# A change to a kernel

A Trainium2 kernel in raw Bass. Each change is traced through the code before it is run; then its result is given, and at the end why.

## The inputs

From the reference program:

~~~python
D_MODEL = 1024
BATCH = 1
SEQ = 512
DEPTH = 4
N_MIXERS = 3
EXPAND = 2
D_INNER = EXPAND * D_MODEL
POOL_WINDOWS = (2, 4, 8, 16)
N_POOL_GROUPS = len(POOL_WINDOWS)
POOL_GROUP = D_INNER // N_POOL_GROUPS
CONV_WIDTH = 3
N_HEADS = 16
QK_NOPE_DIM = 128
QK_ROPE_DIM = 64
V_HEAD_DIM = D_INNER // N_HEADS
Q_LORA_RANK = 384
KV_LORA_RANK = 256
MLA_IN_DIM = Q_LORA_RANK + KV_LORA_RANK + QK_ROPE_DIM + D_INNER
ATTN_SCALE = (QK_NOPE_DIM + QK_ROPE_DIM) ** -0.5
ROPE_BASE = 10000.0
Q_BLOCK = 128
NORM_EPS = 1e-6
MAX_POS_OFFSET = 1024
N_POOL = (DEPTH + 2) // 3
N_CONV = (DEPTH + 1) // 3
N_MLA = DEPTH // 3
DEPTH_2 = 2
CHUNK = 64
EPS = 1e-6
ROPE_THETA = 10000.0
SB_HEAD_DIM = 64
SB_WIDTH = D_MODEL // 2
SB_HEADS = SB_WIDTH // SB_HEAD_DIM
DF_HEAD_DIM = 64
DF_WIDTH = D_MODEL - SB_WIDTH
DF_HEADS = DF_WIDTH // (2 * DF_HEAD_DIM)
MIX_WIDTH = SB_WIDTH + DF_WIDTH
PROJ_WIDTH = 3 * SB_WIDTH + 3 * DF_WIDTH
D_FF = 4 * D_MODEL
_drawn_inputs = setup_inputs
def setup_inputs(seed=0):
    out = dict(first_inputs(seed))
    for name, value in second_inputs(seed + 1).items():
        if name != "x":
            out[name + "_2"] = value
    return out
def setup_inputs(seed=0):
    import zlib
    import numpy as np
    out = dict(_drawn_inputs(seed))
    spreads = {}
    factors = {'pool_scale': 3.173,
     'mla_norm': 8.0,
     'mla_q_norm': 8.0,
     'mla_kv_norm': 8.0,
     'attn_norm_2': 4.046,
     'subln_norm_2': 7.638,
     'lam_q2_2': 8.0,
     'mlp_norm_2': 3.677,
     'final_norm_2': 2.827}
    for name, (base, spread) in spreads.items():
        noise = np.random.default_rng([zlib.crc32(name.encode()), seed]).standard_normal(out[name].shape)
        drawn = base * np.exp(spread * noise) if base else spread * noise
        out[name] = __import__('jax').numpy.asarray(drawn.astype(out[name].dtype))
    for name, factor in factors.items():
        out[name] = (out[name] * factor).astype(out[name].dtype)
    return out
~~~

## The kernel

This version passes the check below. Parts that the changes do not touch are left out, as marked.

~~~python
import itertools
import math
from contextlib import ExitStack
import numpy as np
import concourse.bass as bass
from concourse import mybir
F32 = mybir.dt.float32
F32R = mybir.dt.float32r
I32 = mybir.dt.int32
ALU = mybir.AluOpType
ACT = mybir.ActivationFunctionType
AXX = mybir.AxisListType.X
S = 512
NT = 8
WN = 1024
NRAW = 4
NSPLIT = 3
LOOK = 2
# ... lines 19 to 38 left out
NVEC = _at
C_ID, C_ONE, C_CAUS, C_CHUNK, C_INV, C_CNT, C_SGN, C_EPS = (
    0, 128, 256, 384, 512, 513, 513 + 64, 513 + 65)
NCONST = 513 + 66
KOFF = (0, 512, 896, 1152)
# ... lines 44 to 57 left out
TURN_BANKS = (2, 3, 4, 5, 6, 7, 0, 1)
BACK_BANKS = (4, 5, 6, 7, 2, 3, 4, 5)
# ... lines 60 to 65 stand in the diff
WEIGHT_OF = {"Q1": "A11", "W5": "S1", "Q6": "S2", "Q2": "A12", "Q7": "S3", "Q3": "S4", "Q4": "A22"}
CHAIN_OF = {"Q1": "A", "W5": "C", "Q6": "A", "Q2": "B", "Q7": "A", "Q3": "C", "Q4": "A"}
CHAIN_BEFORE = {"Q6": "Q1", "Q7": "Q6", "Q4": "Q7", "Q3": "W5"}
CHAIN_LAST = ("Q2", "Q3", "Q4")
POST = {"Q1": (0, 0, 1), "W5": (1, 1, -1), "Q6": (0, 1, 1), "Q2": (0, 0, 1), "Q7": (1, 1, -1), "Q3": (0, 1, 1),
        "Q4": (1, 0, -1)}
# ... lines 72 to 78 stand in the diff
    def said(self, *a, **k):
        return self
# ... lines 81 to 85 left out
        self.do = handle
        self.sems = sems
        self.past = {}
    def wait_ge(self, name, value):
        if value > self.past.get(name, 0):
            self.past[name] = value
            self.do.wait_ge(self.sems[name], value)
class Counts:
# ... lines 94 to 98 left out
    def mark(self, name, *results, by=1):
        self.total[name] += by
        for r in results:
            assert r not in self.value or r[0] in ("accfree", "wfree", "stored"), r
            self.value[r] = (name, self.total[name])
        return self.sems[name], by
    def at(self, *result):
        if self.known is None:
# ... lines 107 to 115 stand in the diff
        flips.append((len(units), on))
    def out_units(name, w, rb, first=0):
# ... lines 118 to 127 left out
            if g % 2:
                out_units(f"po{j}", D[f"pool_out{j}"], g // 2)
# ... lines 130 to 138 stand in the diff
    add(("kr",), D["mla_lat"][:, 5120:5632], 512, True)
    for i in range(3):
# ... lines 141 to 182 left out
    for n, u in enumerate(units):
        on = False
        for at, now in flips:
# ... lines 186 to 194 stand in the diff
        i = next(count) % 4 if i is None else i
        table[key] = (i, last[i])
        last[i] = key
    def several(keys):
        for key in keys:
# ... lines 200 to 215 left out
    for i2 in range(8):
# ... lines 217 to 238 left out
        for key, i in (
                (("pj", l, "sq", 0), 0), (("pj", l, "sk", 0), 1), (("sw", l, "dq", 0), 2), (("t1", l, "dq", 0), 3),
                (("sw", l, "dk", 0), 0), (("t1", l, "dk", 0), 1), (("pj", l, "sq", 1), 2), (("sw", l, "dk", 1), 3),
                (("t1", l, "dk", 1), 0), (("pj", l, "sk", 1), 1), (("sw", l, "dk", 2), 2), (("sw", l, "dq", 1), 3),
                (("t1", l, "dk", 2), 1), (("t1", l, "dq", 1), 0), (("sw", l, "dq", 2), 2), (("rs", l, 0), 3),
                (("rt", "df", l, 0), 0), (("sw", l, "dq", 3), 1), (("t1", l, "dq", 2), 0), (("t1", l, "dq", 3), 3),
# ... lines 245 to 256 left out
def program(nc, D, out):
    ctx = ExitStack()
    with ctx:
        def sb(name, cols, dt=F32, parts=128):
            return ctx.enter_context(nc.sbuf_tensor(name, [parts, cols], dt))
        x = [sb(f"x{i}", S) for i in range(8)]
        XH = [sb(f"xh{i}", S, F32R) for i in range(8)]
        XL = [sb(f"xl{i}", S, F32R) for i in range(8)]
        YH = [sb(f"yh{i}", S, F32R) for i in range(8)]
        YL = [sb(f"yl{i}", S, F32R) for i in range(8)]
        g_at = nc.sbuf_base
        G = [sb(f"g{i}", S, F32R) for i in range(20)]
        sets_at = nc.sbuf_base
# ... lines 270 to 272 left out
        def over(name, cols, at, dt=F32):
            return nc.alloc_sbuf_tensor_at(name, [128, cols], dt, offset=at)
# ... lines 275 to 277 left out
        RB = {"A11": over("a11", 2048, g_at + 16384), "A12": over("a12", 2048, g_at + 24576),
              "A21": over("a21", 2048, sets_at + 20480), "A22": over("a22", 2048, sets_at + 28672),
# ... lines 280 to 286 stand in the diff
        R = sb("r", S)
        OB = sb("ob", S)
        ACC = sb("acc", S)
        COS = sb("cos", S)
        SIN = sb("sin", S)
        const = sb("const", NCONST)
        vec = sb("vec", NVEC)
        onesr = sb("onesr", 128, F32R)
        trir = sb("trir", 128, F32R)
        identr = sb("identr", 128, F32R)
        hidden = sb("hidden", 128, F32R)
# ... lines 298 to 304 stand in the diff
        ident = const[:, C_ID:C_ID + 128]
        ones = const[:, C_ONE:C_ONE + 128]
# ... lines 307 to 310 left out
        def vcol(name, i):
            return vec[:, VEC[name] + i:VEC[name] + i + 1]
        def sc(base, i, n=1):
            return small[:, base + i:base + i + n]
        def temp(*key):
            n = temps[key][0]
            return TF[n][:, PAD:PAD + S]
        def shifted(key, d):
            return TF[temps[key][0]][:, PAD - d:PAD + S - d]
        place = {}
        def ps(*key):
            return PS[place.get(key, 0)]
# ... lines 323 to 338 left out
        CD, CR2 = X1[:, 0:S], X1[:, S:2 * S]
# ... lines 340 to 342 left out
        CV = (S1[:, 0:S], S1[:, S:2 * S])
        CB = (S2[:, 0:S], S2[:, S:2 * S])
        R1 = SETS[1][0][:, 0:S]
        LAM, GS = small[:, 60:61], small[:, 61:62]
        def linit(l):
            return 0.8 - 0.6 * math.exp(-0.3 * l)
        def sum_parts(use):
# ... lines 350 to 355 stand in the diff
            return raw[slots[n][0]], ("raw", n)
        def zblock(half, tb):
# ... lines 358 to 364 left out
        def pe_program(handle, c):
# ... lines 366 to 369 left out
            def use(i, key):
                if ring[1][i] is not None:
                    pe.wait_ge(*at("psfree", *ring[1][i]))
# ... lines 373 to 375 left out
            def bank(*key):
                i = ring[0].pop(0)
                ring[0].append(i)
                return use(i, key)
            def unit_ready(n):
                pe.wait_ge(*at("wlo", n))
                return WH[n % NSPLIT], WL[n % NSPLIT]
            def mm3(o, lh, ll, rh_, rl_, start, stop):
                pe.do.matmul(o, lh, rh_, start=start, stop=False)
                pe.do.matmul(o, lh, rl_, start=False, stop=False)
                return pe.do.matmul(o, ll, rh_, start=False, stop=stop)
            def mm3_on(o, lh, ll, rh_, rl_, stop):
                pe.do.matmul(o, lh, rh_, start=False, stop=False, skip_group_check=True)
                pe.do.matmul(o, lh, rl_, start=False, stop=False, skip_group_check=True)
                return pe.do.matmul(o, ll, rh_, start=False, stop=stop, skip_group_check=True)
            def gemm8(key, h, l, ready=None, norm=None):
                n = unit[key]
                wh, wl = unit_ready(n)
# ... lines 394 to 404 left out
            def out_proj(name, rb, first=0):
                for m in range(first, 8):
                    gemm8((name, rb, m), YH, YL, (lambda k: ("yl", name, rb, k)) if m == first else None)
# ... lines 408 to 473 left out
            def pool_layer(j, st):
                for g in range(4):
# ... lines 476 to 482 left out
                    for i2 in range(2):
                        n = unit["grp", j, g, i2]
                        wh, wl = unit_ready(n)
                        for ii in range(2):
                            b = bank("grp", j, g, 2 * i2 + ii)
                            for k in range(4):
# ... lines 489 to 491 left out
                                gh, gl = G[(g % 2) * 8 + k], G[(g % 2) * 8 + 4 + k]
                                mm = mm3(b[:, :], wh[:, cc], wl[:, cc], gh[:, :], gl[:, :], k == 0, k == 3)
# ... lines 494 to 502 stand in the diff
                        xgemm(1, "cz", i)
                    if i2 % 4 == 3:
                        out_proj("co", i2 // 4)
            def turn_probs(src, key):
                for kbs, k0, n in TP:
# ... lines 508 to 514 left out
                    mm.then_inc(*mark("group", ("mm", "tp") + key + (kbs[0],)))
# ... lines 516 to 521 left out
            def mla_layer():
                def q_up(key, n, cols):
                    wh, wl = unit_ready(n)
# ... lines 525 to 529 left out
                def k_up(h, n, c0):
                    wh, wl = unit_ready(n)
# ... lines 532 to 983 left out
        def own_temp(e, at, *key):
            before = temps[key][1]
            if before is not None:
                e.wait_ge(*at("tfree", *before))
            return temp(*key)
        QUARTERS = ((0, 32), (32, 0), (64, 96), (96, 64))
        def act_program(handle, c):
# ... lines 991 to 1010 left out
            def taking(*key):
                weights(unit[key] + LOOK)
            def high(dst, src, need, done, scale=None):
                act.wait_ge(*at(*need))
                if scale is None:
                    act.do.activation(dst, src, ACT.Copy).then_inc(*mark("act", done))
                else:
                    act.do.activation(dst, src, ACT.Copy, scale=scale).then_inc(*mark("act", done))
# ... lines 1019 to 1067 left out
            def out_proj(name, rb, done=None, first=0):
                for m in range(first, 8):
                    taking(name, rb, m)
                    if done:
                        done(m)
            def y_high(name, rb, k, src, need, rows=slice(0, 128), done=None):
                if rb:
                    act.wait_ge(*at("mm", name, rb - 1, 7))
                high(YH[k][rows, :], src, need, done or ("yh", name, rb, k))
            def pool_layer(j, st, done):
                for g in range(4):
                    for i in range(4):
# ... lines 1080 to 1085 left out
                        if g > 1:
                            act.wait_ge(*at("mm", "grp", j, g - 2, 3))
                        pooled = temp("B2" if g % 2 == 0 else "B1", j, g, i)
                        high(G[(g % 2) * 8 + i][:, :], pooled, ("pooled", j, g, i), ("gh", j, g, i))
                    for i in range(4):
                        weights(unit["z", j, g, i] + 3)
                        act.wait_ge(*at("zr", j, g, i))
                        act.do.activation(PZ[i], PZ[i], ACT.Silu).then_inc(*mark("act", ("zs", j, g, i)))
# ... lines 1094 to 1099 left out
            def sines():
                for dst, nm in ((SIN, "sin"), (COS, "cos")):
# ... lines 1102 to 1128 stand in the diff
                key = (l, name, k) if name else (l, k)
                for qd, o in QUARTERS:
                    a = act.do.activation(sw[qd:qd + 32, :], src[o:o + 32, :], ACT.Copy)
                a.then_inc(*mark("act", ("sw",) + key))
            def turn_high(dst, key, need, before=None):
                if before:
                    act.wait_ge(*at(*before))
# ... lines 1136 to 1291 left out
                        act.do.activation(R[:, :], ps("rb")[:, :], ACT.Copy).then_inc(
                            *mark("act", ("rstd", 6), ("psfree", "rb")))
# ... lines 1294 to 1313 left out
                    swap(l, nm, h, ps(nm, l, h), ("mm", nm, l, h))
# ... lines 1315 to 1547 left out
                def t_high(q, k):
                    high(TT[k][:, 0:1024], TS[:, :], ("tsum", q, k), ("tth", q, k))
# ... lines 1550 to 1630 left out
        def dve_program(handle, c):
# ... lines 1632 to 1634 left out
            def mine():
                return "dve", c.total["dve"]
            def weights(n):
                while made[0] <= min(n, len(units) - 1):
                    k = made[0]
                    made[0] += 1
                    _, ncol, dup, on_pool = units[k]
# ... lines 1642 to 1655 left out
            def taking(*key):
                weights(unit[key] + LOOK)
            def low(dst, src, h, need, *done):
                dve.wait_ge(*at(*need))
                dve.do.tensor_tensor(dst, src, f(h), ALU.subtract).then_inc(*mark("dve", *done))
# ... lines 1661 to 1663 left out
            def recip_root(use, dst):
# ... lines 1665 to 1667 left out
                dve.wait_ge(*at("root", use))
                dve.do.reciprocal(dst, temp(*rt_key(use))).then_inc(
# ... lines 1670 to 1673 left out
            def scaled(dst, st, key, *done):
                dve.wait_ge(*at("mm", *key))
                dve.wait_ge(*at("rstd", st))
                dve.do.tensor_tensor(dst, ps(*key)[:, :], R[:, :], ALU.mult).then_inc(
                    *mark("dve", ("psfree",) + key, *done))
            def x_low(st, m):
                low_scaled(XL[m][:, :], x[m][:, :], XH[m][:, :], vcol(NORMS[st], m), ("xh", st, m), ("xl", st, m))
            def add_out(m, key, *done):
# ... lines 1682 to 1691 stand in the diff
                        low_scaled(XL[m][:, :], x[m][:, :], XH[m][:, :], vcol("attn_norm0", m), ("xh", 4, m),
                                   ("xl", 4, m))
            def load():
                weights(0)
                dve.wait_ge(*at("vec"))
# ... lines 1697 to 1701 left out
                dve.wait_ge(*at("const"))
# ... lines 1703 to 1705 left out
                dve.do.tensor_scalar(hidden[:, :], m_before, 1.0, -NEG, ALU.subtract, ALU.mult).then_inc(
                    *mark("dve", ("ones",)))
            def pool_layer(j, st, out_st):
                sc_name = f"pool_scale{j}"
                for g in range(4):
                    w = 2 ** (g + 1)
                    for i in range(4):
# ... lines 1713 to 1722 left out
                        for d in range(g + 1):
                            dst = (names[d % 2],) + key
# ... lines 1725 to 1747 left out
                    for i2 in range(2):
                        taking("grp", j, g, i2)
                        for i in (2 * i2, 2 * i2 + 1):
                            key = (j, g, i)
                            t = own_temp(dve, at, "gy", *key)
                            dve.wait_ge(*at("mm", "grp", *key))
                            dve.wait_ge(*at("zs", *key))
                            dve.do.scalar_tensor_tensor(t, ps("grp", *key)[:, :], vcol(sc_name, 4 * g + i), PZ[i],
                                                        ALU.mult, ALU.mult).then_inc(
                                *mark("dve", ("gy",) + key, ("psfree", "grp") + key))
                            yi = (g % 2) * 4 + i
                            low(YL[yi][:, :], t, YH[yi][:, :], ("yh", f"po{j}", g // 2, yi),
                                ("yl", f"po{j}", g // 2, yi), ("tfree", "gy") + key)
# ... lines 1761 to 1773 stand in the diff
                            *mark("dve", ("psfree", "cc", i)))
                        taking("ch", i)
                        t = own_temp(dve, at, "ch", i)
                        dve.wait_ge(*at("mm", "ch", i))
# ... lines 1778 to 1791 stand in the diff
                            dve.wait_ge(*at("czy", i - 2))
                        dve.do.tensor_tensor(CB[i % 2], ps("cb", i)[:, :], CV[i % 2], ALU.mult).then_inc(
                            *mark("dve", ("cb", i), ("psfree", "cb", i)))
# ... lines 1795 to 1810 stand in the diff
                    dve.wait_ge(*at(*n))
                dve.do.tensor_tensor(t1, src, COS[:, :], ALU.mult).then_inc(*mark("dve", ("ta",) + key, *done))
# ... lines 1813 to 1830 left out
            def positions():
                dve.wait_ge(*at("pos"))
                dve.do.tensor_copy(OB[:, :], POS.bitcast(I32)).then_inc(*mark("dve"))
                dve.wait_ge(*mine())
                dve.do.tensor_scalar(OB[:, :], OB[:, :], const[:, C_INV:C_INV + 1], None, ALU.mult).then_inc(*mark("dve"))
            def angle(nm, r, turn, back):
                dve.wait_ge(*mine())
                dve.do.tensor_scalar(TURNS, OB[:, :], 1.0 / TWO_PI, turn, ALU.mult, ALU.add).then_inc(*mark("dve"))
                dve.wait_ge(*mine())
                dve.do.tensor_scalar(TURNS, TURNS, MAGIC, None, ALU.add).then_inc(*mark("dve"))
                dve.wait_ge(*mine())
                dve.do.tensor_scalar(TURNS, TURNS, MAGIC, None, ALU.subtract).then_inc(*mark("dve"))
                for src, step in ((OB[:, :], C1), (r, C2), (r, C3)):
                    dve.wait_ge(*mine())
                    dve.do.scalar_tensor_tensor(r, TURNS, -step, src, ALU.mult, ALU.add).then_inc(*mark("dve"))
                if back:
                    dve.wait_ge(*mine())
                    dve.do.tensor_scalar(r, r, back, None, ALU.add).then_inc(*mark("dve"))
                dve.wait_ge(*mine())
                dve.do.tensor_scalar(r, r, PI_LO, -PI_LO, ALU.min, ALU.max).then_inc(*mark("dve", ("angle", nm)))
# ... lines 1851 to 1904 left out
                def gate(h):
                    scaled(Z3[h % 3], 2, ("mz", h), ("mz", h))
# ... lines 1907 to 2086 left out
                        dve.do.tensor_tensor(SA[:, k0:k0 + n], SL[:, k0:k0 + n], ps("sb", l, h, kbs[0])[:, 0:n],
                                             ALU.subtract).then_inc(
                            *mark("dve", ("logw", l, h, kbs[0]), ("psfree", "sb", l, h, kbs[0])))
# ... lines 2090 to 2312 left out
                def t_low(q, k):
                    low(TT[k][:, 1024:2048], TS[:, :], TT[k][:, 0:1024], ("tth", q, k), ("ttl", q, k))
# ... lines 2315 to 2429 left out
        def pool_program(handle, c):
# ... lines 2431 to 2433 left out
            def mine():
                return "pool", c.total["pool"]
# ... lines 2436 to 2456 left out
            def taking(*key):
                weights(unit[key] + LOOK)
# ... lines 2459 to 2468 left out
            def turn(key, *done):
                sw, t1 = temp("sw", *key), temp("t1", *key)
# ... lines 2471 to 2475 left out
            def out_proj(name, rb, st=None, first=0):
                for m in range(first, 8):
                    taking(name, rb, m)
                    if st is not None and m:
                        add_square(st, m)
                        if st == 4:
                            pool.wait_ge(*at("sq2", m))
                            pool.wait_ge(*at("obsq", m - 1))
                            pool.do.tensor_tensor(OB[:, :], OB[:, :], temp("sq2", m), ALU.add).then_inc(
                                *mark("pool", ("obsq", m), ("tfree", "sq2", m)))
            def pool_layer(j, st):
                for g in range(4):
                    for i in range(4):
                        taking("u", j, g, i)
                    for i in range(4):
                        taking("z", j, g, i)
# ... lines 2492 to 2514 stand in the diff
                        pool.wait_ge(*at("rec", "m", h, base))
                        for i, qb in enumerate(qbs):
# ... lines 2517 to 2649 left out
            second_layer(1)
        def sp_program(handle, c):
            sp = Engine(handle, sems)
# ... lines 2653 to 2667 stand in the diff
                    if q % 4:
                        sp.wait_ge(*at("wlo", unit["zq", q - 1, "W5", kk]))
                        sp.wait_ge(*at("wsrc", q - 1, "S2", kk))
                    else:
                        sp.wait_ge(*at("mm", "pv", q // 4, "d", 3))
                    sp.do.dma_start(RB["S1"][:, kk * 1024:kk * 1024 + 1024], D["ff2t"][q, 1, 0, kk]).then_inc(
                        *mark(f"ff2base{kk}", ("wbase", q, kk), by=16))
                    for name, half, rows in PIECES:
                        if q % 4:
                            if name in ("A11", "A12"):
                                sp.wait_ge(*at("wsrc", q - 1, "S4", kk))
                            sp.wait_ge(*at("wlo", unit["zq", q - 1, {"A11": "Q6", "A12": "Q3", "A21": "Q7",
                                                                     "A22": "Q4"}[name], kk]))
                        else:
                            sp.wait_ge(*at("mm", "ss", q // 4, 7, 0))
                            sp.wait_ge(*at("mm", "pv", q // 4, "d", 3))
                        sp.do.dma_start(RB[name][:, kk * 1024:kk * 1024 + 1024], D["ff2t"][q, half, rows, kk]).then_inc(
# ... lines 2685 to 2830 left out
    lam = np.stack([np.concatenate([i["lam_q1_2"][l], i["lam_k1_2"][l], i["lam_q2_2"][l], i["lam_k2_2"][l]])
                    for l in range(2)])
# ... lines 2833 to 2841 left out
    arrays, D = {}, {}
# ... lines 2843 to 2845 left out
        D[name] = nc.dram_tensor(f"in_{name}", a.shape, _mybir.dt.from_np(a.dtype), kind="ExternalInput").ap()
# ... lines 2847 to 2850 left out
~~~

## The check

Each version is built for the chip and then run in the instruction-level simulator with its race detector on. The run must end, and the outputs must be finite and agree with the reference within bounds. A version can fail by a data race, a semaphore race, a deadlock, NaN or inf, wrong values, a read of memory that it has not written, or a refusal by the build. The simulator fills memory that was never written with NaN and refuses most reads of bytes that still belong to an earlier tile. The race detector takes semaphore waits and drains, with what follows from them, as order. Queue order serves between TensorE's matmuls and transposes, except in the row-tile case below; on another engine it does not order a compute instruction's write after an earlier compute instruction's read, whatever the distance. It also counts as data races, when nothing orders them, two engines on one PSUM bank and 32-partition quadrant, reads included; two matmuls from different row tiles of one tiling mode into one bank and quadrant; and two Pool instructions in which different Q7 cores both read or both write the same 16 partitions, the cores being counted from each operand's start partition. A wait on an engine's compute instruction covers its earlier compute instructions. Most reads of SBUF or PSUM bytes last written under another tensor's name are refused, padding included.

## Change 1, to the kernel above

~~~diff
--- before.py
+++ after.py
@@ -60,6 +60,9 @@
 SUMS_SPLIT = (1, 2, 3, 5, 7)
 NORM_AT = 5
 LAST_ROWS = (1, 0, 4, 2, 3, 5, 7, 6)
+CONV_BLOCKS = (2, 3, 4, 5, 6, 8, 9, 10, 11, 12, 13, 14)
+CONV_PAIRS = ((16, 32), (0, 48))
+CONV_PARTS = (("Q1", "Q2"), ("Q6", "W5"), ("Q7", "Q3"), ("Q4",))
 FF_ORDER = (0, 4, 1, 5, 2, 6, 3, 7)
 PRODUCTS = ("Q1", "Q2", "Q6", "W5", "Q7", "Q3", "Q4")
 PIECES = (("A11", 0, 0), ("A21", 1, 0), ("A12", 0, 1), ("A22", 1, 1))
@@ -72,7 +75,7 @@
 POST_BEFORE = {"Q2": "Q1", "Q7": "W5", "Q3": "Q6"}
 ROWS_Y = {"Q1": (0, 0), "Q2": (4, 0), "Q3": (4, 256)}
 ROWS_T = {"W5": 0, "Q6": 1, "Q7": 2, "Q4": 3}
-SEMS = ("xin0", "xin1", "xin2", "xin3", "xin4", "xin5", "xin6", "xin7", "consts", "vec", "raw0", "raw1", "raw2", "raw3", "pos", "lam", "cos", "sin", "fn", "out",
+SEMS = ("xin0", "xin1", "xin2", "xin3", "xin4", "xin5", "xin6", "xin7", "consts", "vec", "raw0", "raw1", "raw2", "raw3", "raw4", "raw5", "pos", "lam", "cos", "sin", "fn", "out",
         "ff2A110", "ff2A111", "ff2A120", "ff2A121", "ff2A210", "ff2A211", "ff2A220", "ff2A221",
         "ff2base0", "ff2base1", "ff2S10", "ff2S11", "ff2S30", "ff2S31", "group", "whi", "wlo", "wlop", "act", "dve", "pool")
 class Quiet:
@@ -107,9 +110,11 @@
             return "act", 0
         return self.known[result]
 def unit_table(D):
-    units, index, lows = [], {}, False
-    def add(key, src, ncol, dup=False):
+    units, index, loads, wide, narrow = [], {}, [], [], []
+    def add(key, src, ncol, dup=False, load=True):
         index[key] = len(units)
+        if load and not isinstance(src, tuple):
+            loads.append(len(units))
         units.append([src, ncol, dup])
     flips = []
     def low(on):
@@ -130,9 +135,21 @@
     pool_units(0)
     for i2 in range(8):
         for i in (2 * i2, 2 * i2 + 1):
+            if i in CONV_BLOCKS:
+                for j in range(4):
+                    for p, (first, second) in enumerate(CONV_PAIRS):
+                        part = (D["conv_in"][0, first + i], ("S", i, p, 0), ("S", i, p, 1),
+                                D["conv_in"][0, second + i])[j]
+                        add(("cp", i, p, j), part, 512 if j == 3 else 1024, load=j == 0)
+                if i == CONV_BLOCKS[1]:
+                    wide.append(len(loads))
+                loads.extend(index["cp", i, p, j] for p, j in ((0, 0), (1, 0), (0, 3), (1, 3)) if j == 3)
+                continue
             for off, nm in ((16, "cc"), (32, "ch"), (0, "cb"), (48, "cz")):
                 add((nm, i), D["conv_in"][0, off + i], 1024)
         if i2 % 4 == 3:
+            if i2 == 7:
+                narrow.append(len(loads))
             out_units("co", D["conv_out"], i2 // 4)
     for i in (3, 4):
         add(("lat", i), D["mla_lat"][:, i * 1024:(i + 1) * 1024], 1024)
@@ -186,9 +203,17 @@
             if at + (0 if now else 0) <= max(n - LOOK, 0):
                 on = now
         u.append(on)
-    loaded = [n for n, u in enumerate(units) if not isinstance(u[0], tuple)]
-    slots = {n: (i % NRAW, loaded[i - NRAW] if i >= NRAW else None) for i, n in enumerate(loaded)}
-    return units, index, slots
+    queue, holder, slots = list(range(NRAW)), {}, {}
+    for i, n in enumerate(loads):
+        if i in wide:
+            queue = [NRAW, NRAW + 1] + queue
+        if i in narrow:
+            queue = [q for q in queue if q < NRAW]
+        q = queue.pop(0)
+        queue.append(q)
+        slots[n] = q, holder.get(q)
+        holder[q] = n
+    return units, index, slots, loads
 def temp_table():
     table, last, count = {}, [None] * 4, itertools.count()
     def add(key, i=None):
@@ -280,7 +305,10 @@
               "S1": over("wsum1", 2048, g_at + 32768)}
         RB["S2"], RB["S3"], RB["S4"] = RB["A11"], RB["A21"], RB["A12"]
         TS = over("tsum", 1024, sets_at + 36864)
-        raw = [sb(f"raw{i}", WN) for i in range(NRAW)]
+        TC = [over(f"tc{k}", 2048, g_at + 8192 * k, F32R) for k in range(4)]
+        SW = [over("sw0", 2048, g_at + 32768), over("sw1", 2048, sets_at + 30720)]
+        RX = [over(f"rx{k}", 1024, sets_at + 10240 + 4096 * k) for k in range(2)]
+        raw = [sb(f"raw{i}", WN) for i in range(NRAW)] + RX
         WH = [sb(f"wh{i}", WN, F32R) for i in range(NSPLIT)]
         WL = [sb(f"wl{i}", WN, F32R) for i in range(NSPLIT)]
         TF = [sb(f"t{i}", S + PAD) for i in range(4)]
@@ -298,7 +326,9 @@
         small = sb("small", 64)
         PS = [ctx.enter_context(nc.psum_tensor(f"ps{i}", [128, S], F32)) for i in range(8)]
         sems = {n: ctx.enter_context(nc.semaphore(f"s_{n}")) for n in SEMS}
-        units, unit, slots = unit_table(D)
+        units, unit, slots, loads = unit_table(D)
+        conv_first = {unit["cp", i, p, 0]: (i, p) for i in CONV_BLOCKS for p in range(2)}
+        conv_last = {unit["cp", i, p, 3] for i in CONV_BLOCKS for p in range(2)}
         temps = temp_table()
         def f(ap):
             return ap.bitcast(F32)
@@ -350,6 +380,11 @@
             return (PTH[:, 0:S], PTL[:, 0:S]) if use in (2, 5, 7) else (DFH[:, 0:S], DFL[:, 0:S])
         def weight_source(n):
             src, ncol = units[n][0:2]
+            if n in conv_last:
+                return raw[slots[n][0]][:, 512:1024], ("raw", n)
+            if isinstance(src, tuple) and src[0] == "S":
+                _, i, p, half = src
+                return SW[p][:, half * 1024:half * 1024 + 1024], ("ws", i, p, half)
             if isinstance(src, tuple):
                 q, name, kk = src
                 return RB[WEIGHT_OF[name]][:, kk * 1024:kk * 1024 + 1024], ("wsrc", q, WEIGHT_OF[name], kk)
@@ -494,9 +529,49 @@
                             mm.then_inc(*mark("group", ("mm", "grp", j, g, 2 * i2 + ii), ("wfree", n)))
                     if g % 2:
                         out_proj(f"po{j}", g // 2)
+            def conv_part(i, p, j):
+                n = unit["cp", i, p, j]
+                wh, wl = unit_ready(n)
+                if j == 0:
+                    bank("cA", i, p)
+                    bank("cB", i, p)
+                for c, name in enumerate(CONV_PARTS[j]):
+                    chain = CHAIN_OF[name]
+                    o = ps("cA", i, p)[:, 0:256] if chain == "A" else ps("cB", i, p)[:, 256 * "BC".index(chain):
+                                                                                  256 * "BC".index(chain) + 256]
+                    if name == "Q6":
+                        pe.wait_ge(*at("ca1", i, p))
+                    if name == "Q7":
+                        pe.wait_ge(*at("ca2", i, p))
+                    if name == "Q3":
+                        pe.wait_ge(*at("cc1", i, p))
+                    if name == "Q4":
+                        pe.wait_ge(*at("ca3", i, p))
+                    for k in range(4):
+                        cc = slice(c * 512 + k * 128, c * 512 + k * 128 + 128)
+                        if name in ROWS_Y:
+                            y0, c0 = ROWS_Y[name]
+                            xh, xl = XH[y0 + k][:, c0:c0 + 256], XL[y0 + k][:, c0:c0 + 256]
+                        else:
+                            c0 = ROWS_T[name] * 256
+                            pe.wait_ge(*at("tcl", k))
+                            xh, xl = TC[k][:, c0:c0 + 256], TC[k][:, 1024 + c0:1024 + c0 + 256]
+                        if name in CHAIN_BEFORE:
+                            mm = mm3_on(o, wh[:, cc], wl[:, cc], xh, xl, k == 3)
+                        else:
+                            mm = mm3(o, wh[:, cc], wl[:, cc], xh, xl, k == 0, k == 3)
+                    done = [("mm", "c", i, p, name)]
+                    if name == CONV_PARTS[j][-1]:
+                        done.append(("wfree", n))
+                    mm.then_inc(*mark("group", *done))
             def conv_layer():
                 for i2 in range(8):
                     for i in (2 * i2, 2 * i2 + 1):
+                        if i in CONV_BLOCKS:
+                            for j in range(4):
+                                for p in range(2):
+                                    conv_part(i, p, j)
+                            continue
                         xgemm(1, "cc", i, first=i == 0)
                         xgemm(1, "ch", i, norm=1 if i == 0 else None)
                         xgemm(1, "cb", i)
@@ -1102,27 +1177,102 @@
                     act.wait_ge(*at("angle", nm))
                     act.do.activation(dst[:, :], dst[:, :], ACT.Sin).then_inc(*mark("act", (nm,)))
             def conv_layer(done):
+                def tap(i):
+                    act.wait_ge(*at("ch", i))
+                    if i > 1:
+                        act.wait_ge(*at("cb", i - 2))
+                    act.do.activation(CV[i % 2], temp("ch", i), ACT.Copy, scale=vcol("conv_w2", i)).then_inc(
+                        *mark("act", ("cv2", i)))
+                def gate(i):
+                    t = temp("cz", i)
+                    act.wait_ge(*at("czr", i))
+                    act.do.activation(t, t, ACT.Silu).then_inc(*mark("act", ("czs", i)))
+                def y_out(i):
+                    y_high("co", i // 8, i % 8, temp("cz", i), ("czy", i))
+                def x_scaled(k):
+                    if k:
+                        act.wait_ge(*at("tcs", k - 1))
+                    for dst, m in ((COS, k), (SIN, k + 4)):
+                        act.wait_ge(*at("x", 1, m))
+                        a = act.do.activation(dst[:, :], x[m][:, :], ACT.Copy, scale=vcol("conv_norm", m))
+                    a.then_inc(*mark("act", ("xg", k)))
+                def t_high(k):
+                    if k == 0:
+                        act.wait_ge(*at("mm", "grp", 0, 3, 3))
+                    high(TC[k][:, 0:1024], RX[k % 2][:, :], ("tcs", k), ("tch", k))
+                def first_sum(i, p):
+                    o = CB[i % 2] if p else CD
+                    if p and i > 1:
+                        act.wait_ge(*at("czy", i - 2))
+                    if not p:
+                        act.wait_ge(*at("ch", i - 1))
+                    act.wait_ge(*at("mm", "c", i, p, "Q1"))
+                    act.do.activation(o[:, 0:256], ps("cA", i, p)[:, 0:256], ACT.Copy).then_inc(
+                        *mark("act", ("ca1", i, p)))
+                def second_sums(i, p):
+                    o = CB[i % 2] if p else CD
+                    act.wait_ge(*at("mm", "c", i, p, "Q6"))
+                    act.do.activation(o[:, 256:512], ps("cA", i, p)[:, 0:256], ACT.Copy).then_inc(
+                        *mark("act", ("ca2", i, p)))
+                    t = own_temp(act, at, "cz" if p else "ch", i)
+                    act.wait_ge(*at("mm", "c", i, p, "W5"))
+                    act.do.activation(t[:, 256:512], ps("cB", i, p)[:, 256:512], ACT.Copy).then_inc(
+                        *mark("act", ("cc1", i, p)))
+                def seven(i):
+                    late = i - 1 in CONV_BLOCKS
+                    for s in range(8):
+                        if s == 1:
+                            first_sum(i, 0)
+                        if s == 2:
+                            first_sum(i, 1)
+                        if s in (3, 4):
+                            second_sums(i, s - 3)
+                        if late and s == 0:
+                            tap(i - 1)
+                        if late and s == 1:
+                            gate(i - 1)
+                        weights(unit["cp", i, s % 2, s // 2] + LOOK)
+                        if late and s == 4:
+                            y_out(i - 1)
+                def eight(i):
+                    late = i - 1 in CONV_BLOCKS
+                    taking("cc", i)
+                    if i == 0:
+                        root(1, 1024)
+                    if late:
+                        tap(i - 1)
+                        gate(i - 1)
+                    if i == 1:
+                        t_high(1)
+                        x_scaled(2)
+                    taking("ch", i)
+                    if late:
+                        y_out(i - 1)
+                    tap(i)
+                    if i == 1:
+                        t_high(2)
+                        x_scaled(3)
+                    taking("cb", i)
+                    if i == 0:
+                        x_scaled(0)
+                    taking("cz", i)
+                    if i == 0:
+                        t_high(0)
+                        x_scaled(1)
+                    if i == 1:
+                        t_high(3)
+                    gate(i)
+                    y_out(i)
                 for i2 in range(8):
                     for i in (2 * i2, 2 * i2 + 1):
-                        taking("cc", i)
-                        if i == 0:
-                            root(1, 1024)
-                        taking("ch", i)
-                        act.wait_ge(*at("ch", i))
-                        if i > 1:
-                            act.wait_ge(*at("cb", i - 2))
-                        act.do.activation(CV[i % 2], temp("ch", i), ACT.Copy, scale=vcol("conv_w2", i)).then_inc(
-                            *mark("act", ("cv2", i)))
-                        taking("cb", i)
-                        taking("cz", i)
-                        t = temp("cz", i)
-                        act.wait_ge(*at("czr", i))
-                        act.do.activation(t, t, ACT.Silu).then_inc(*mark("act", ("czs", i)))
-                        y_high("co", i // 8, i % 8, t, ("czy", i))
-                        if i == 5:
-                            sines()
+                        if i in CONV_BLOCKS:
+                            seven(i)
+                        else:
+                            eight(i)
                     if i2 % 4 == 3:
                         out_proj("co", i2 // 4, done if i2 == 7 else None)
+                    if i2 == 3:
+                        sines()
             def swap(l, name, k, src, need, psum=None):
                 sw = own_temp(act, at, "sw", l, name, k) if name else own_temp(act, at, "sw", l, k)
                 act.wait_ge(*at(*need))
@@ -1682,10 +1832,12 @@
                 dve.wait_ge(*at("mm", *key))
                 dve.do.tensor_tensor(x[m][:, :], ps(*key)[:, :], x[m][:, :], ALU.add).then_inc(
                     *mark("dve", ("psfree",) + key, *done))
-            def out_proj(name, rb, st=None, first=0):
+            def out_proj(name, rb, st=None, first=0, between={}):
                 for m in range(first, 8):
                     taking(name, rb, m)
                     add_out(m, (name, rb, m), ("x", name, rb, m) if st is None else ("x", st, m))
+                    if m in between:
+                        between[m]()
                     if st is not None and st != "mid" and st < 8:
                         x_low(st, m)
                     if st == "mid":
@@ -1761,13 +1913,91 @@
                     if g % 2:
                         out_proj(f"po{j}", g // 2, out_st if g == 3 else None)
             def conv_layer():
+                def taps(i):
+                    a = CV[i % 2]
+                    dve.wait_ge(*at("cv2", i))
+                    dve.do.scalar_tensor_tensor(a, shifted(("ch", i), 1), vcol("conv_w1", i), a, ALU.mult,
+                                                ALU.add).then_inc(*mark("dve"))
+                    dve.wait_ge(*mine())
+                    dve.do.scalar_tensor_tensor(a, shifted(("ch", i), 2), vcol("conv_w0", i), a, ALU.mult,
+                                                ALU.add).then_inc(*mark("dve", ("cv0", i), ("tfree", "ch", i)))
+                def y_out(i):
+                    low(YL[i % 8][:, :], temp("cz", i), YH[i % 8][:, :], ("yh", "co", i // 8, i % 8),
+                        ("yl", "co", i // 8, i % 8), ("tfree", "cz", i))
+                def t_low(k):
+                    low(TC[k][:, 1024:2048], RX[k % 2][:, :], TC[k][:, 0:1024], ("tch", k), ("tcl", k))
+                def third_sum(i, p):
+                    t = temp("cz" if p else "ch", i)
+                    dve.wait_ge(*at("mm", "c", i, p, "Q7"))
+                    dve.wait_ge(*at("cc1", i, p))
+                    dve.do.tensor_tensor(t[:, 256:512], ps("cA", i, p)[:, 0:256], t[:, 256:512], ALU.add).then_inc(
+                        *mark("dve", ("ca3", i, p)))
+                def upper(i, p):
+                    o = CB[i % 2] if p else CD
+                    dve.wait_ge(*at("mm", "c", i, p, "Q3"))
+                    dve.wait_ge(*at("ca2", i, p))
+                    dve.do.tensor_tensor(o, ps("cB", i, p)[:, :], o, ALU.add).then_inc(
+                        *mark("dve", ("cup", i, p), ("psfree", "cB", i, p)))
+                def both_scaled(i):
+                    dve.wait_ge(*at("cup", i, 0))
+                    dve.do.tensor_tensor(CD, CD, CR2, ALU.mult).then_inc(*mark("dve", ("cd", i)))
+                def lower(i, p, half):
+                    t, by = temp("cz" if p else "ch", i), R if p else CD
+                    cc = slice(256 * half, 256 * half + 256)
+                    if not p:
+                        dve.wait_ge(*at("cd", i))
+                    if half:
+                        dve.wait_ge(*at("ca3", i, p))
+                        dve.do.scalar_tensor_tensor(t[:, cc], t[:, cc], -1.0, by[:, cc], ALU.mult, ALU.mult).then_inc(
+                            *mark("dve", ("clow", i, p)))
+                    else:
+                        dve.wait_ge(*at("mm", "c", i, p, "Q4"))
+                        dve.do.scalar_tensor_tensor(t[:, cc], ps("cA", i, p)[:, 0:256], -1.0, by[:, cc], ALU.mult,
+                                                    ALU.mult).then_inc(
+                            *mark("dve", ("czr" if p else "ch", i), ("psfree", "cA", i, p)))
+                def gated(i):
+                    o = CB[i % 2]
+                    dve.wait_ge(*at("cup", i, 1))
+                    dve.wait_ge(*at("cv", i))
+                    dve.do.tensor_tensor(o, o, CV[i % 2], ALU.mult).then_inc(*mark("dve", ("cb", i)))
+                def seven(i):
+                    late = i - 1 in CONV_BLOCKS
+                    for s in range(8):
+                        if late and s == 0:
+                            lower(i - 1, 1, 1)
+                            lower(i - 1, 1, 0)
+                        if late and s == 1:
+                            taps(i - 1)
+                        if late and s == 2:
+                            gated(i - 1)
+                        if s == 5:
+                            third_sum(i, 0)
+                            upper(i, 0)
+                            both_scaled(i)
+                        if s == 6:
+                            third_sum(i, 1)
+                            lower(i, 0, 1)
+                        if s == 7:
+                            lower(i, 0, 0)
+                            upper(i, 1)
+                        weights(unit["cp", i, s % 2, s // 2] + LOOK)
+                        if late and s == 4:
+                            y_out(i - 1)
                 for i2 in range(8):
                     for i in (2 * i2, 2 * i2 + 1):
+                        if i in CONV_BLOCKS:
+                            seven(i)
+                            continue
+                        late = i - 1 in CONV_BLOCKS
                         taking("cc", i)
                         if i == 0:
                             recip_root(1, R[:, :])
                             dve.wait_ge(*mine())
                             dve.do.tensor_tensor(CR2, R[:, :], R[:, :], ALU.mult).then_inc(*mark("dve", ("r2",)))
+                        if late:
+                            lower(i - 1, 1, 1)
+                            lower(i - 1, 1, 0)
+                            taps(i - 1)
                         dve.wait_ge(*at("mm", "cc", i))
                         dve.wait_ge(*at("r2"))
                         dve.do.tensor_tensor(CD, ps("cc", i)[:, :], CR2, ALU.mult).then_inc(
@@ -1778,14 +2008,16 @@
                         dve.wait_ge(*at("psfree", "cc", i))
                         dve.do.tensor_tensor(t, ps("ch", i)[:, :], CD, ALU.mult).then_inc(
                             *mark("dve", ("ch", i), ("psfree", "ch", i)))
-                        a = CV[i % 2]
-                        dve.wait_ge(*at("cv2", i))
-                        dve.do.scalar_tensor_tensor(a, shifted(("ch", i), 1), vcol("conv_w1", i), a, ALU.mult,
-                                                    ALU.add).then_inc(*mark("dve"))
-                        dve.wait_ge(*mine())
-                        dve.do.scalar_tensor_tensor(a, shifted(("ch", i), 2), vcol("conv_w0", i), a, ALU.mult,
-                                                    ALU.add).then_inc(*mark("dve", ("cv0", i), ("tfree", "ch", i)))
+                        if late:
+                            gated(i - 1)
+                        taps(i)
+                        if i == 1:
+                            t_low(1)
+                        if late:
+                            y_out(i - 1)
                         taking("cb", i)
+                        if i == 1:
+                            t_low(2)
                         dve.wait_ge(*at("mm", "cb", i))
                         dve.wait_ge(*at("cv", i))
                         if i > 1:
@@ -1795,16 +2027,16 @@
                         taking("cz", i)
                         t = own_temp(dve, at, "cz", i)
                         scaled(t, 1, ("cz", i), ("czr", i))
-                        low(YL[i % 8][:, :], t, YH[i % 8][:, :], ("yh", "co", i // 8, i % 8),
-                            ("yl", "co", i // 8, i % 8), ("tfree", "cz", i))
+                        if i == 0:
+                            t_low(0)
                         if i == 1:
-                            positions()
-                        if i == 2:
-                            angle("sin", SIN[:, :], 0.0, 0.0)
-                        if i == 3:
-                            angle("cos", COS[:, :], 0.25, math.pi / 2)
-                    if i2 % 4 == 3:
-                        out_proj("co", i2 // 4, 2 if i2 == 7 else None)
+                            t_low(3)
+                        y_out(i)
+                    if i2 == 3:
+                        out_proj("co", 0, between={1: positions, 2: lambda: angle("sin", SIN[:, :], 0.0, 0.0),
+                                                   4: lambda: angle("cos", COS[:, :], 0.25, math.pi / 2)})
+                    if i2 == 7:
+                        out_proj("co", 1, 2)
             def turn_cos(key, src, need, *done):
                 t1 = own_temp(dve, at, "t1", *key)
                 for n in need:
@@ -2492,23 +2724,71 @@
                     if g % 2:
                         out_proj(f"po{j}", g // 2, st if g == 3 else None)
             def conv_layer():
-                for i2 in range(8):
-                    for i in (2 * i2, 2 * i2 + 1):
-                        taking("ch", i)
-                        pool.wait_ge(*at("cv0", i))
-                        pool.wait_ge(*at("rstd", 1))
-                        pool.do.tensor_tensor(CV[i % 2], CV[i % 2], R[:, :], ALU.mult).then_inc(*mark("pool", ("cv", i)))
-                        taking("cz", i)
-                        t = temp("cz", i)
-                        pool.wait_ge(*at("czs", i))
-                        pool.wait_ge(*at("cb", i))
-                        pool.do.tensor_tensor(t, t, CB[i % 2], ALU.mult).then_inc(*mark("pool", ("czy", i)))
-                        if i == 6:
-                            pool.wait_ge(*at("sin"))
-                            pool.do.tensor_scalar(SIN[:, :], SIN[:, :], const[:, C_SGN:C_SGN + 1], None,
-                                                  ALU.mult).then_inc(*mark("pool", ("sinr",)))
-                    if i2 % 4 == 3:
-                        out_proj("co", i2 // 4, 2 if i2 == 7 else None)
+                def taps(i):
+                    pool.wait_ge(*at("cv0", i))
+                    pool.wait_ge(*at("rstd", 1))
+                    pool.do.tensor_tensor(CV[i % 2], CV[i % 2], R[:, :], ALU.mult).then_inc(*mark("pool", ("cv", i)))
+                def gated(i):
+                    t = temp("cz", i)
+                    pool.wait_ge(*at("czs", i))
+                    pool.wait_ge(*at("cb", i))
+                    pool.do.tensor_tensor(t, t, CB[i % 2], ALU.mult).then_inc(*mark("pool", ("czy", i)))
+                def t_sums(k):
+                    y, y4, t = COS, SIN, RX[k % 2]
+                    t1, t2, t3, t4 = [t[:, 256 * n:256 * n + 256] for n in range(4)]
+                    pool.wait_ge(*at("xg", k))
+                    if k > 1:
+                        pool.wait_ge(*at("tcl", k - 2))
+                    pool.do.tensor_tensor(t1, y[:, 0:256], y[:, 256:512], ALU.subtract).then_inc(
+                        *mark("pool", ("tc1", k)))
+                    pool.do.tensor_tensor(t3, y4[:, 256:512], y[:, 256:512], ALU.subtract)
+                    pool.wait_ge(*at("tc1", k))
+                    pool.do.tensor_tensor(t2, t1, y4[:, 256:512], ALU.add).then_inc(*mark("pool", ("tc2", k)))
+                    pool.wait_ge(*at("tc2", k))
+                    pool.do.tensor_tensor(t4, t2, y4[:, 0:256], ALU.subtract).then_inc(*mark("pool", ("tc4", k)))
+                    pool.wait_ge(*at("tc4", k))
+                    pool.do.tensor_scalar(t2, t2, -1.0, None, ALU.mult).then_inc(*mark("pool", ("tcs", k)))
+                def w_sums(i, p):
+                    first, last = unit["cp", i, p, 0], unit["cp", i, p, 3]
+                    a, b = raw[slots[first][0]], raw[slots[last][0]]
+                    s2, s1, s3, s4 = [SW[p][:, 512 * n:512 * n + 512] for n in range(4)]
+                    pool.wait_ge(*at("raw", last))
+                    before = max((m for m in CONV_BLOCKS if m < i), default=None)
+                    if before is not None:
+                        pool.wait_ge(*at("wlo", unit["cp", before, p, 1]))
+                    pool.do.tensor_tensor(s1, b[:, 0:512], b[:, 512:1024], ALU.add).then_inc(
+                        *mark("pool", ("ws1", i, p)))
+                    pool.wait_ge(*at("raw", first))
+                    if before is not None:
+                        pool.wait_ge(*at("wlo", unit["cp", before, p, 2]))
+                    pool.do.tensor_tensor(s3, a[:, 0:512], b[:, 0:512], ALU.add)
+                    pool.wait_ge(*at("ws1", i, p))
+                    pool.do.tensor_tensor(s2, s1, a[:, 0:512], ALU.add).then_inc(*mark("pool", ("ws", i, p, 0)))
+                    pool.wait_ge(*at("ws", i, p, 0))
+                    pool.do.tensor_tensor(s4, s2, a[:, 512:1024], ALU.add).then_inc(*mark("pool", ("ws", i, p, 1)))
+                for i in range(16):
+                    if i - 1 in CONV_BLOCKS:
+                        taps(i - 1)
+                        gated(i - 1)
+                    if i not in CONV_BLOCKS:
+                        taps(i)
+                    if i < 2:
+                        t_sums(2 * i)
+                    if i == 1:
+                        t_sums(3)
+                    if i not in CONV_BLOCKS:
+                        gated(i)
+                    if i == 0:
+                        t_sums(1)
+                    if i + 1 in CONV_BLOCKS:
+                        for p in range(2):
+                            w_sums(i + 1, p)
+                    if i == 7:
+                        out_proj("co", 0)
+                        pool.wait_ge(*at("sin"))
+                        pool.do.tensor_scalar(SIN[:, :], SIN[:, :], const[:, C_SGN:C_SGN + 1], None,
+                                              ALU.mult).then_inc(*mark("pool", ("sinr",)))
+                out_proj("co", 1, 2)
             def mla_layer():
                 def probs(h):
                     for base, qbs in MLA_SETS:
@@ -2653,15 +2933,17 @@
             mark, at = c.mark, c.at
             made = [0]
             def weights(n):
-                while made[0] <= min(n, len(units) - 1):
-                    k = made[0]
+                while made[0] < len(loads) and (loads[made[0]] <= n or loads[made[0]] in conv_last):
+                    k = loads[made[0]]
                     made[0] += 1
-                    src, ncol, _, _ = units[k]
-                    if isinstance(src, tuple):
-                        continue
+                    src, ncol = units[k][0], 1024 if k in conv_last else units[k][1]
                     slot, before = slots[k]
                     if before is not None:
                         sp.wait_ge(*at("wlo", before))
+                    elif slot >= NRAW:
+                        sp.wait_ge(*at("tcl", 3))
+                    if before in conv_first:
+                        sp.wait_ge(*at("ws", *conv_first[before], 1))
                     sp.do.dma_start(raw[slot][:, 0:ncol], src).then_inc(*mark(f"raw{slot}", ("raw", k), by=16))
             def pieces(q):
                 for kk in range(2):
~~~

### Trace

**Step 1. Hunks in order.**
- Constants name 12 conv blocks (not 0, 1, 7, 15), two pairs and four parts. Semaphores `raw4`, `raw5` are added.
- `unit_table` keeps a load list; the slot queue widens to 6 and narrows to 4.
- `TC`, `SW`, `RX` are placed over the G and sets regions; `raw` gains `RX`.
- `weight_source` gains two cases.
- PE gains `conv_part` with banks `cA`, `cB`.
- ACT, DVE and Pool conv layers are rewritten; `COS`/`SIN` become scratch; sines move after block 7.
- SP walks `loads`.

**Step 2. Addresses.** G is 20 × 2048 = 40960 B. `TC` covers 0..32768 and `sw0` 32768..40960, so they meet without overlap. `RX` covers sets_at+10240..18432 and `sw1` 30720..38912. They are disjoint. The lines placing SETS, `PZ`, `POS` and `TURNS` are left out, so a clash of `POS` or `TURNS` with them cannot be judged. SBUF grows by nothing: all three are overlays.

**Step 3. Is the seven-product algebra right?** Let a1, a2 be the halves of the first block and b1, b2 of the second, with X11, X12, X21, X22 the activations. Weights: s1=b1+b2, s3=a1+b1, s2=s1+a1, s4=s2+a2. Activations: t1=X11−X12, t3=X22−X12, t2 finally −(X11−X12+X22), t4=(X11−X12+X22)−X21.
- Upper left: Q1+Q2 = a1X11+a2X21.
- Upper right: Q1+Q6+W5+Q3. The X11 terms are a1−s2+s1 = 0; X12: s2−s1 = a1, cancelled to a1; X22: −s2+s4 = a2. Correct.
- Lower left: −(Q1+Q6+Q7+Q4). X11: −(a1−s2+b2) = b1; X21: b2; X12: −(s2−s3−b2) = 0; X22: −(−s2+s3+b2) = 0. Correct.
- Lower right: −(Q1+Q6+Q7+W5). X11: −(a1−s2+s1)=0; X12: −(s2−s3−s1) = b1, since s3−s2+s1 = a1+b1−a1; X22: s2−s3 = b2. Correct.

`ROWS_T` puts W5, Q6, Q7, Q4 on t1..t4, and `SW` order s2,s1,s3,s4 matches `("Q6","W5")`, `("Q7","Q3")`. The −1.0 in `lower` supplies the sign, and R or R² scaling matches the old path.

**Step 4. Do the PSUM bits survive?** `cB` holds Q2 in 0:256 and W5 in 256:512, both with start. The Trainium skill's PSUM page says first_mm clears the bank's bits, not data. Q2 is finished before W5 starts, so it keeps its sum; Q3 then adds over columns whose bits W5 set. `cA` gets one start, at Q1, then Q6, Q7, Q4 add.

**Step 5. Bank sharing.** ACT reads `cA` after Q1 while PE writes Q2 in `cB`. Q6 waits `ca1`, Q7 waits `ca2`, Q3 waits `cc1`, Q4 waits `ca3`. DVE's `upper` waits Q3, itself behind `cc1`. `psfree cA` rides on the read after Q4 and `psfree cB` on `upper`. No read meets a write or another engine's read.

**Step 6. T sums.** Trip k=0: ACT writes `COS`,`SIN` (`xg 0`), Pool writes `RX[0]`, ACT makes the high half, DVE the low. k=1: `x_scaled` waits `tcs 0`, behind all Pool reads. k=2: Pool waits `tcl 0` before rewriting `RX[0]`; k=3 waits `tcl 1`. The in-place negation of t2 waits `tc4`, which read it. `TC` over G waits `("mm","grp",0,3,3)`, the last group matmul reading G. DVE's `t_low(3)` precedes `angle`, so `SIN` is not rewritten under Pool's reads.

**Step 7. Could blocks 0 and 1 deadlock?** ACT at block 1: `t_high(1)`, `x_scaled(2)`, `tap(1)`, `t_high(2)`, `x_scaled(3)`, `t_high(3)`, `gate(1)`. Pool: `taps(1)`, `t_sums(2)`, `t_sums(3)`, `gated(1)`. `t_high(2)` needs `taps(1)`, needing `cv0 1` from DVE before DVE's `t_low(1)`; `t_low(1)` needs only `tch 1`, issued earlier. No cycle.

**Step 8. Middle trip, block 3.** Units run j outer, p inner, as s does. DVE at s=5 waits Q7 of unit s=4; weights through s=6 exist. At s=7 it waits Q4 of unit 6; weights through 8 exist. ACT at s=3 waits unit 2, made earlier. ACT `y_out(2)` at s=4 needs Pool `gated(2)`, needing `cb 2` from DVE s=2 and `czs` from ACT s=1. Pool's `w_sums(4)` comes after `gated(2)` and waits low halves of block 3 units 2..5, made by DVE s=3. Nothing circles.

**Step 9. Reuse of CD, CB, temps.** ACT writes `CD` after `ch i-1`, the mark of DVE's last read. It writes `CB[i%2]` after `czy i-2`. At block 7 DVE itself rewrites `CD` after reading it in `lower(6,0,0)`; queue order would not serve, but `taps(6)` waits `cv2`, which waited `ch 6`. `own_temp` waits `tfree`, and `lower` half 1 waits `ca3`.

**Step 10. Slots.** Block 2 takes the four slots. After f0, f1 of block 3, slots 4 and 5 go to its two last blocks; SP waits `tcl 3` first, past every `RX` read. A slot of a first block waits `wlo` and `ws(..,1)`. A slot of a last block waits `wlo` of part 3, whose engine had already consumed `ws` sums. The DMA moves 1024 columns while part 3 splits 512:1024. Each slot has its own semaphore. After block 15 the queue drops 4 and 5.

**Step 11. SW reuse.** s1 waits `wlo` of part 1 of the previous block; s3 and s4 wait part 2. s2 is also read by Pool's own s4, and the part 2 wait lies behind that s4. Names stay the same between write and read.

**Step 12. Last trips and Pool splits.** Block 15 runs `lower(14)`, `taps(14)`, `gated(14)` and `y_out(14)` before its own y, so the output projection has all eight rows. Pool no longer calls `taking` in conv. Whether a conv unit is marked for Pool depends on flips left out; the printed conv loop calls no `low`.

**Step 13. Sines.** `positions` and both `angle` calls sit in the first output projection; ACT's sines follow its own, and Pool waits `sin` after its own. DVE never waits on them there, so no cycle forms.

**Step 14. Weighing.** No printed line yields a fault. The riskiest access is SP's DMA into `RX`, closed by `sp.wait_ge(*at("tcl", 3))`. What remains is the unseen placement of `POS` and `TURNS`. The forecast is that the version passes.

Verdict before the run: it passes the check (chance of passing: 72 in 100).

### Result

The version passed the check. It also gave the right result on a Trainium2 chip.

## Why change 1 passed

A near version deadlocked:

~~~text
DeadlockException: Deadlock detected!
simulate(): machine quiescent with 15 timeline(s) still parked — deadlock:
  Core 0: ACT waits for PL, PL waits for ACT.
  Core 0: ACT is stuck at I-2775 (Activation, kernel.py:1091): s_pool (Sem142) is 27 and must be >= 31. PL I-1122 (TensorTensor, kernel.py:2735) would add 1, but comes 1 instruction after I-1121, where PL is stuck; 217 more instructions would add to it.
  Core 0: PL is s
~~~

From that version to this one:

~~~diff
--- before.py
+++ after.py
@@ -1256,10 +1256,10 @@
                     if i == 0:
                         x_scaled(0)
-                    if i == 1:
-                        t_high(3)
                     taking("cz", i)
                     if i == 0:
                         t_high(0)
                         x_scaled(1)
+                    if i == 1:
+                        t_high(3)
                     gate(i)
                     y_out(i)
@@ -2746,5 +2746,7 @@
                     pool.do.tensor_tensor(t2, t1, y4[:, 256:512], ALU.add).then_inc(*mark("pool", ("tc2", k)))
                     pool.wait_ge(*at("tc2", k))
-                    pool.do.tensor_tensor(t4, t2, y4[:, 0:256], ALU.subtract).then_inc(*mark("pool", ("tcs", k)))
+                    pool.do.tensor_tensor(t4, t2, y4[:, 0:256], ALU.subtract).then_inc(*mark("pool", ("tc4", k)))
+                    pool.wait_ge(*at("tc4", k))
+                    pool.do.tensor_scalar(t2, t2, -1.0, None, ALU.mult).then_inc(*mark("pool", ("tcs", k)))
                 def w_sums(i, p):
                     first, last = unit["cp", i, p, 0], unit["cp", i, p, 3]
@@ -2773,8 +2775,10 @@
                     if i < 2:
                         t_sums(2 * i)
+                    if i == 1:
+                        t_sums(3)
                     if i not in CONV_BLOCKS:
                         gated(i)
-                    if i < 2:
-                        t_sums(2 * i + 1)
+                    if i == 0:
+                        t_sums(1)
                     if i + 1 in CONV_BLOCKS:
                         for p in range(2):
@@ -2937,4 +2941,6 @@
                     if before is not None:
                         sp.wait_ge(*at("wlo", before))
+                    elif slot >= NRAW:
+                        sp.wait_ge(*at("tcl", 3))
                     if before in conv_first:
                         sp.wait_ge(*at("ws", *conv_first[before], 1))
~~~

The easiest place to break is block 1, where ACT and Pool hand work back and forth. ACT issues `t_high(3)`, which waits `tcs 3`, before `gate(1)`, which marks `czs 1`. Pool must therefore finish `t_sums(3)` before `gated(1)` waits `czs 1`. The lines `if i == 1: t_sums(3)` ahead of `gated(i)` ensure this. Its inputs come earlier: `xg 3` from `x_scaled(3)`, and `tcl 1` from DVE's `t_low(1)`.

In the near version Pool ran `gated(1)` first and `t_sums(2 * i + 1)` after it. The message fits: ACT needs `s_pool` at 31 and finds 27. There `gated(1)` would give 28, and the three marks of `t_sums(3)` give 29, 30 and 31. PL stands at I-1121, one before the TensorTensor I-1122 that would add 1, that of `gated(1)`: by the hunk header, line 2735 is the `tensor_tensor` in Pool's `gated`. The detail of its wait is cut off, but the message says "PL waits for ACT", and of the two waits in `gated` only `czs 1` is marked by ACT.

Moving `t_high(3)` past `taking("cz", i)` still leaves it before `gate(i)`, so that move alone does not break the cycle; that version was not run. The rule comes from the code: each queue is in order, and the two engines may not each wait for a mark placed behind the other's wait.

The trace in hindsight. Step 7 decides the case but tests the wrong links. It lists both orders correctly, then follows `t_high(2)` and `t_low(1)`; the pair `t_high(3)` before `gate(1)` against `t_sums(3)` before `gated(1)` is left untested.

Step 12 is false in "Pool no longer calls `taking` in conv": the conv layer calls `out_proj("co", 0)` and `out_proj("co", 1, 2)`, and Pool's `out_proj` calls `taking(name, rb, m)`. Only the calls `taking("ch", i)` and `taking("cz", i)` in the block loop went.

The algebra of step 3, unit counts of step 8 and slots of step 10 recount correctly. Steps 2 and 12 rested on left-out lines; the pass settles for the simulator the doubt over `POS` and `TURNS`.

To carry over. When work for a later stage is interleaved into two in-order engine queues, list per block every wait and mark of both queues and check each crossing pair, the last one included, for a mark placed behind the other's wait.
